# A change to a kernel

A Trainium2 kernel in raw Bass. Each change is traced through the code before it is run; then its result is given, and at the end why.

## The inputs

From the reference program:

~~~python
D_MODEL = 1024
BATCH = 1
SEQ = 256
DEPTH = 2
CHUNK = 64
Q_BLOCK = 128
PLE_DIM = 256
MLA_HEADS = 16
MLA_Q_LORA = D_MODEL // 2
MLA_KV_LORA = D_MODEL // 4
MLA_NOPE = 128
MLA_ROPE = 64
MLA_V = 128
ROPE_THETA = 10000.0
GLA_HEADS = 4
GLA_QK = D_MODEL // 2
GLA_VD = D_MODEL
GLA_DK = GLA_QK // GLA_HEADS
GLA_DV = GLA_VD // GLA_HEADS
GLA_GATE_RANK = 16
GLA_TAU = 16.0
D_FF = 2816
CONV_W = 3
N_MLA = (DEPTH + 1) // 2
N_GLA = DEPTH // 2
DN_ALPHA = (2 * DEPTH) ** 0.25
DN_BETA = (8 * DEPTH) ** -0.25
EPS = 1e-5
NEG_INF = -1e30
N_META = 16
N_A = DEPTH // 2
N_B = DEPTH - N_A
N_HEADS = 8
HEAD_DIM = D_MODEL // N_HEADS
CONV_WIDTH = 3
BLOCK = 128
PAD = (-N_META) % BLOCK
LN_EPS = 1e-5
DEEPNORM_ALPHA = (2 * DEPTH) ** 0.25
DEEPNORM_BETA = (8 * DEPTH) ** -0.25
NEG_INF_2 = -1e30
_drawn_inputs = setup_inputs
def setup_inputs(seed=0):
    out = dict(first_inputs(seed))
    for name, value in second_inputs(seed + 1).items():
        if name != "x":
            out[name + "_2"] = value
    return out
def setup_inputs(seed=0):
    import zlib
    import numpy as np
    out = dict(_drawn_inputs(seed))
    spreads = {}
    factors = {'mla_q_norm': 8.0,
     'mla_kv_norm': 8.0,
     'mla_w_uk': 2.784,
     'gla_b_a': 5.992,
     'gla_o_norm': 33.534,
     'ln1_g': 3.667,
     'ln1_b': 3.928,
     'ln2_g': 3.893,
     'ln2_b': 3.982,
     'ffn_conv_b': 8.0,
     'ple_b_gate': 54.844,
     'f_bias_2': 60.552}
    for name, (base, spread) in spreads.items():
        noise = np.random.default_rng([zlib.crc32(name.encode()), seed]).standard_normal(out[name].shape)
        drawn = base * np.exp(spread * noise) if base else spread * noise
        out[name] = __import__('jax').numpy.asarray(drawn.astype(out[name].dtype))
    for name, factor in factors.items():
        out[name] = (out[name] * factor).astype(out[name].dtype)
    return out
~~~

## The kernel

This version passes the check below. Parts that the changes do not touch are left out, as marked.

~~~python
from contextlib import ExitStack
import numpy as np
import concourse.bass as bass
from concourse import mybir
F32 = mybir.dt.float32
F32R = mybir.dt.float32r
I32 = mybir.dt.int32
ALU = mybir.AluOpType
ACT = mybir.ActivationFunctionType
AX_X = mybir.AxisListType.X
P = 128
D = 1024
KD = D // P
SEQ = 256
META = 16
T = META + SEQ
TOK = slice(META, T)
# ... lines 18 to 26 left out
NEG = -1e30
# ... lines 28 to 46 left out
MLA_MID_BANK = ((1,), (2,), (0, 1), (2,), (0,), (1, 2), (0, 1), (2,), (3,), (0, 1))
MLA_O_BANK = (2, 3, 0, 1)
MLA_HALF = {"qn": 0, "qr": 4, "kn": 6, "v": 8}
def mla_source(half, what, i):
    return 7 + 10 * half + MLA_HALF[what] + i
SOURCE = list(range(7))
for _what, _n in (("qr", 2), ("qn", 4), ("kn", 2), ("v", 2)):
    SOURCE += [mla_source(0, _what, _i) for _i in range(_n)]
SOURCE += [mla_source(1, _what, _i) for _what, _i in MLA_MID]
SOURCE += list(range(27, 43, 2)) + list(range(28, 43, 2))
SOURCE += list(range(43, UNITS))
for _unit, _next in ((109, 43), (218, 152), (407, 475), (119, 124)):
    SOURCE.remove(_unit)
    SOURCE.insert(SOURCE.index(_next), _unit)
LN = {"mla": 0, "ffn0": 1, "gla": 2, "ffn1": 3, "ffn2": 4, "conv": 5, "ffn3": 6, "ffn4": 7, "att": 8, "ffn5": 9}
X_SPLIT = {}
for _i, _s in enumerate(["init", "ln0", "ln1", "ple0", "ln2", "ln3", "ple1", "ln4", "ln5", "ln6", "ln7", "ln8"]):
    X_SPLIT[_s] = 8 * _i
H_SPLIT = {}
_c = 0
for _s, _n in (("mla", 16), ("ffn0", NF), ("gla", 8), ("ffn1", NF), ("ffn2", NF), ("conv", 8),
               ("ffn3", NF), ("ffn4", NF), ("att", 8), ("ffn5", NF)):
    H_SPLIT[_s] = _c
    _c += _n
CONV_FFNS = (0, 1)
# ... lines 72 to 77 stand in the diff
VECS = [("q_norm", 4), ("kv_norm", 2), ("o_norm", 8), ("ln_g", 10 * 8), ("ln_b", 10 * 8),
        ("conv_w", 2 * 3 * 2 * NF), ("conv_b", 2 * 2 * NF), ("ple_b", 2 * 8), ("sconv_w", 3 * 8), ("f_bias", 1)]
COL = {}
NPAR = 0
for _name, _n in VECS:
    COL[_name] = NPAR
    NPAR += _n
CONSTS = [("ident", P), ("suffix", P), ("swap", P), ("chunk_of", 2), ("inv_freq", 1), ("rope_sign", 1), ("one16", 1)]
CCOL = {}
NCON = 0
for _name, _n in CONSTS:
    CCOL[_name] = NCON
    NCON += _n
def token_blocks(cw):
    if cw.start:
        return [(META, P), (META + P, P)]
    return [(0, 96), (88, 96), (176, 96)]
R_EVICTED = (1, 2, 3, 4, 5, 8, 9, 10)
R_SILU = (1, 2, 3, 6, 7, 8, 9, 10)
def sm_at(a):
    return a % 3 if a >= 16 else a % 2
def sum_place(cw):
    return (6, 2 * P) if cw.start else (4, 0)
def ffn_cols(f):
    return slice(0, T) if f in (2, 3) else TOK
def build(nc, stream, xT, metaT, pT, pos, params, consts, causal, wa2, out):
    ctx = ExitStack()
    with ctx:
        def sb(name, shape, dt=F32):
            return ctx.enter_context(nc.sbuf_tensor(name, shape, dt))
        def sem(name):
            return ctx.enter_context(nc.semaphore(name))
# ... lines 110 to 130 left out
        acc1 = sb("acc1", [P, T])
        acc2 = sb("acc2", [P, T])
# ... lines 133 to 155 left out
        sq = view(work, 6016, KD, T)
# ... lines 157 to 205 left out
        g_rstd = view(tmp, 1360, 2, 4)
        vT = view(tmp, 0, 2, T)
        mask_a = view(tmp, 544, 416)
        sm_a = view(tmp, 544, 3, 416)
        pt_a = view(tmp, 1792, 2, 384)
        ptm_a = view(tmp, 2560, 2, SEQ)
        row_mean = cols[:, 20:23]
        row_var = cols[:, 24:27]
        row_c = cols[:, 28:32]
        cq_col = view(cols, 44, 2, 8)
        w_landed = [sem(f"w_landed{i}") for i in range(SLOTS)]
        w_hi_ready = sem("w_hi_ready")
        w_lo_ready = sem("w_lo_ready")
        unit_done = sem("unit_done")
        in_x, in_x_end, in_meta, in_pos, in_par, in_con, in_p, in_causal, in_wa2, out_done = (
            sem(n) for n in ("in_x", "in_x_end", "in_meta", "in_pos", "in_par", "in_con", "in_p", "in_causal", "in_wa2", "out_done"))
        zeroed = sem("zeroed")
        x_hi_ready = sem("x_hi_ready")
        x_split = sem("x_split")
        meta_split = sem("meta_split")
        h_hi_ready = sem("h_hi_ready")
        h_split = sem("h_split")
        act_step = sem("act_step")
        dve_step = sem("dve_step")
# ... lines 230 to 236 stand in the diff
        mean_spread = sem("mean_spread")
        rstd_spread = sem("rstd_spread")
        down_tile = sem("down_tile")
        var_ready = sem("var_ready")
        std_ready = sem("std_ready")
        normed = sem("normed")
        x_ready = sem("x_ready")
        rope_arg = sem("rope_arg")
        rope_tab = sem("rope_tab")
        mla_mask = sem("mla_mask")
        c_copied = sem("c_copied")
        c_sums = sem("c_sums")
        c_pooled = sem("c_pooled")
        c_var = sem("c_var")
        c_std = sem("c_std")
        c_rstd = sem("c_rstd")
        c_spread = sem("c_spread_rstd")
        c_normed = sem("c_normed")
        c_hi = sem("c_hi")
        c_split = sem("c_split")
        kr_swapped = sem("kr_swapped")
        kr_ready = sem("kr_ready")
        q_copied = sem("q_copied")
        qr_copied = sem("qr_copied")
# ... lines 261 to 328 left out
        cols_of = {name: slice(0, T) if name in ("ffn2", "conv", "ffn3") else TOK for name in LN}
        pooled_of = {name: 6 if name == "gla" else 7 for name in LN}
        def each_unit(phase, body, n=None, first=0):
            n = n or dict(PHASES)[phase]
            base = BASE[phase] + first
# ... lines 334 to 337 left out
        def _(sp):
# ... lines 339 to 341 left out
            def load_x(half):
                k = slice(4 * half, 4 * half + 4)
                rows = slice(4 * half * P, (4 * half + 4) * P)
# ... lines 345 to 371 left out
        def _(act):
# ... lines 373 to 378 left out
            steps = [0]
            def link(ins):
                steps[0] += 1
                ins.then_inc(act_step, 1)
                act.wait_ge(act_step, steps[0])
            def squares(k, tiles, cols):
                for n in tiles:
                    act.wait_ge(y_ready, KD * k + n + 1)
                    nc.scalar.activation(sq[:, n, cols], y[:, n, cols], ACT.Square).then_inc(sq_ready, 1)
# ... lines 388 to 394 left out
            def layer_norm(k, cw):
# ... lines 396 to 398 left out
                if k == 9:
                    act.wait_ge(last_spread, 1)
                    nc.scalar.activation(acc1[:, cw], ps[:, 4, 0:SEQ], ACT.Copy).then_inc(last_mean, 1)
                for n in range(KD if k < 9 else 6):
                    act.wait_ge(normed, KD * k + n + 1)
                    if k == LN["ffn4"] and n in (0, 2, 4):
                        act.wait_ge(late_read, n // 2 + 1)
                    elif k == LN["ffn4"] and n == 6:
# ... lines 407 to 413 left out
            def exponentials(a, w0, w1, sm):
                at = 4 * (a % 2)
                act.wait_ge(maxed, a + 1)
                for b, part in ((0, slice(0, w0)), (1, slice(w0, w0 + w1))):
# ... lines 418 to 420 left out
            def ffn(f):
                cw = ffn_cols(f)
                n_cols = cw.stop - cw.start
                conv = f in CONV_FFNS
                def up(u, slot, i, j, r):
                    jb = r // 2
                    if conv:
# ... lines 428 to 436 left out
                                                 ACT.Gelu_apprx_tanh).then_inc(gated, 1)
                    else:
                        hi_next(u)
                        if r % 2 == 0:
                            act.wait_ge(unit_done, u + 1)
                            nc.scalar.activation(f_act[:, jb, 0:n_cols], ps[:, slot, 0:n_cols], ACT.Silu).then_inc(gated, 1)
                    if r % 2 == 1:
                        act.wait_ge(h_ready, f * NF + j + 1)
                        nc.scalar.activation(h_hi[:, bass.ds(j, 1), cw], f_h[:, jb:jb + 1, 0:n_cols],
                                             ACT.Copy).then_inc(h_hi_ready, 1)
                def down(u, slot, i, j, r):
                    hi_next(u)
                warm(ACT.Gelu_apprx_tanh if conv else ACT.Silu)
                for i in range(2 * NF):
                    u = BASE[f"up{f}"] + i
                    up(u, u % BANKS, i, i // 2, i % BANKS)
                    if conv and i == 11:
                        projected(f, 0)
                warm(ACT.Sqrt)
                k = LN[f"ffn{f}"]
                last = BASE[f"down{f}"] + 21
                each_unit(f"down{f}", down, 10)
                squares(k, range(4), cw)
                hi_next(BASE[f"down{f}"] + 10)
                each_unit(f"down{f}", down, 10, 11)
# ... lines 462 to 469 stand in the diff
                    squares(k, (5, 6, 7), cw)
            def projected(l, i):
                act.wait_ge(unit_done, PROJ[l, i] + 1)
                for b in range(2):
                    two = pp[:, 4 * i + 2 * b:4 * i + 2 * b + 2, :].rearrange("p a b -> p (a b)")
                    nc.scalar.activation(two, ps[:, 4 + b, :], ACT.Copy).then_inc(pp_copied, 1)
            def embedding(l):
                u = BASE[f"gate{l}"]
                hi_next(u)
                warm(ACT.Sigmoid)
                for n in range(KD):
                    slot = (u + n) % BANKS
                    act.wait_ge(unit_done, u + n + 1)
                    nc.scalar.activation(f_act[:, n % 2, 0:SEQ], ps[:, slot, 0:SEQ], ACT.Sigmoid,
                                         bias=pcol("ple_b", KD * l + n)).then_inc(sig_ready, 1)
                    if n == 0:
                        projected(l, 1)
                    elif n == 1:
                        hi_next(u + 1)
                    for m in ([n - 1] if 0 < n < KD - 1 else [n - 1, n] if n else []):
                        act.wait_ge(px_ready, KD * l + m + 1)
                        nc.scalar.activation(b_hi[:, m, TOK], x[:, m, TOK], ACT.Copy).then_inc(x_hi_ready, 1)
                    if n >= 2:
                        hi_next(u + n)
# ... lines 494 to 499 left out
            def plain(phase, k, cw, embedded=None):
# ... lines 501 to 504 left out
                for i in range(KD):
# ... lines 506 to 509 left out
                    squares(k, [i], cw)
# ... lines 511 to 580 left out
            for i in range(18):
# ... lines 582 to 585 left out
                if i < 10:
# ... lines 587 to 590 left out
                    elif what == "qn":
                        mla_query(u, n, banks[0])
                    elif what == "kn":
# ... lines 594 to 608 left out
            ffn(0)
            layer_norm(LN["ffn0"], TOK)
# ... lines 611 to 685 left out
            ffn(1)
            layer_norm(LN["ffn1"], TOK)
            embedding(1)
            ffn(2)
            layer_norm(LN["ffn2"], slice(0, T))
# ... lines 691 to 699 left out
            plain("conv_out", LN["conv"], slice(0, T))
            layer_norm(LN["conv"], slice(0, T))
            ffn(3)
            layer_norm(LN["ffn3"], slice(0, T))
# ... lines 704 to 723 left out
            ffn(4)
            layer_norm(LN["ffn4"], TOK)
# ... lines 726 to 748 left out
                    att_mixed(i - 1)
                if 0 <= i < 8:
                    act.wait_ge(turned, a + 1)
                    if i >= 2:
                        act.wait_ge(mixed, a - 1)
                    nc.scalar.activation(pt_a[:, a % 2, :], ps[:, 6 + a % 2, 0:384], ACT.Copy).then_inc(turned_sb, 1)
                    nc.scalar.activation(ptm_a[:, a % 2, :], ps[:, 2 + a % 2, SEQ:512], ACT.Copy).then_inc(turned_sb, 1)
                if 1 <= i < 3:
                    att_mixed(i - 1)
                if 3 <= i < 6:
                    hi_next(BASE["att_o"] + i - 3)
            warm(ACT.Sqrt)
            squares(LN["att"], range(5), TOK)
            u = BASE["att_o"]
            hi_next(u + 3)
            squares(LN["att"], [5], TOK)
            hi_next(u + 4)
            hi_next(u + 5)
            squares(LN["att"], [6], TOK)
            hi_next(u + 6)
            squares(LN["att"], [7], TOK)
            hi_next(u + 7)
            layer_norm(LN["att"], TOK)
            ffn(5)
            layer_norm(LN["ffn5"], TOK)
# ... lines 774 to 791 stand in the diff
                    before = c_sq[:, first, :] if n == first + 1 else acc[:, TOK]
                    ins = nc.gpsimd.tensor_tensor(acc[:, TOK], before, c_sq[:, n, :], ALU.add)
                    ins.then_inc(c_pooled if n == last - 1 else pool_step, 1)
                    if n < last - 1:
# ... lines 796 to 802 stand in the diff
        @block.vector
        def _(dve):
            def lo(u):
                if u < UNITS:
                    dve.wait_ge(w_hi_ready, u + 1)
                    nc.vector.tensor_tensor(w_lo[:, u % SLOTS, :], raw[:, u % SLOTS, :], w_hi[:, u % SLOTS, :].bitcast(F32),
                                            ALU.subtract).then_inc(w_lo_ready, 1)
            def lo_next(u):
                lo(u + AHEAD)
            steps = [0]
            def link(*ins):
                steps[0] += 1
                ins[-1].then_inc(dve_step, 1)
                dve.wait_ge(dve_step, steps[0])
# ... lines 817 to 822 stand in the diff
                mean, spread = row_mean[0:rows, 0:blocks], row_var[0:rows, 0:blocks]
                def summed(bank, base):
                    return ps[0:rows, bank, base:base + blocks * P].rearrange("p (b w) -> p b w", w=P)[:, :, 0]
                dve.wait_ge(stats_ready, k + 1)
                nc.vector.tensor_scalar(mean, summed(6, 0), 1.0 / D, None, ALU.mult).then_inc(mean_ready, 1)
                dve.wait_ge(mean_ready, k + 1)
                link(nc.vector.tensor_tensor(spread, mean, mean, ALU.mult))
                link(nc.vector.scalar_tensor_tensor(spread, summed(*sum_place(cw)), 1.0 / D, spread, ALU.mult, ALU.subtract))
                nc.vector.tensor_scalar(spread, spread, 0.0, EPS, ALU.max, ALU.add).then_inc(var_ready, 1)
                def less_mean(n):
                    steps[0] += 1
                    nc.vector.tensor_tensor(y[:, n, cw], y[:, n, cw], ps[:, 7, 0:n_cols], ALU.subtract).then_inc(dve_step, 1)
                    return steps[0]
                lessened = []
                if not covered:
                    dve.wait_ge(mean_spread, k + 1)
                    lessened.append(less_mean(0))
                dve.wait_ge(std_ready, k + 1)
                nc.vector.reciprocal(spread, spread).then_inc(rstd_ready, 1)
                dve.wait_ge(mean_spread, k + 1)
                for n in range(len(lessened), 2 if covered else 3):
                    lessened.append(less_mean(n))
                dve.wait_ge(rstd_spread, k + 1)
                def scaled(n):
                    if k == 9 and n >= 4:
# ... lines 848 to 852 left out
                def shifted(n):
                    dve.wait_ge(normed, KD * k + n + 1)
                    return nc.vector.tensor_scalar(x[:, n, cw], y[:, n, cw], pcol("ln_b", KD * k + n), None, ALU.add)
# ... lines 856 to 861 left out
                for n in range(KD):
                    if k < 9:
                        dve.wait_ge(x_hi_ready, X_SPLIT[split] + n + 1)
                        nc.vector.scalar_tensor_tensor(a_lo[:, n, cw], y[:, n, cw], pcol("ln_b", KD * k + n),
                                                       a_hi[:, n, cw].bitcast(F32), ALU.add, ALU.subtract).then_inc(x_split, 1)
# ... lines 867 to 875 left out
            def masked(t, first, w0, w1, sm, mask, mla):
                a = first + t
# ... lines 878 to 882 left out
                if mla:
                    link(nc.vector.scalar_tensor_tensor(sm[:, sm_at(a), :], ps[:, bank, 0:w0 + w1], MLA_SCALE, mask,
                                                        ALU.mult, ALU.add))
                else:
                    nc.vector.scalar_tensor_tensor(sm[:, sm_at(a), 0:w0], ps[:, bank, 0:w0],
                                                   cq_col[:, 0, t:t + 1], mask[:, t, 0:w0], ALU.add, ALU.add)
                    link(nc.vector.scalar_tensor_tensor(sm[:, sm_at(a), w0:w0 + w1], ps[:, bank, w0:w0 + w1],
                                                        cq_col[:, 1, t:t + 1], mask[:, t, w0:w0 + w1],
                                                        ALU.add, ALU.add))
# ... lines 892 to 905 left out
            def ffn(f):
                cw = ffn_cols(f)
                n_cols = cw.stop - cw.start
                conv = f in CONV_FFNS
                base = H_SPLIT[f"ffn{f}"]
                def taps(t, jb, slot, i, dve_count):
                    w = COL["conv_w"] + 3 * f * 2 * NF
                    nc.vector.scalar_tensor_tensor(t[:, jb, 1:SEQ], ps[:, slot, 0:SEQ - 1],
                                                   par[:, bass.ds(w + 2 * NF + i, 1)], t[:, jb, 1:SEQ],
                                                   ALU.mult, ALU.add).then_inc(tapped, 1)
                    dve.wait_ge(tapped, dve_count)
                    return nc.vector.scalar_tensor_tensor(t[:, jb, 2:SEQ], ps[:, slot, 0:SEQ - 2],
                                                          par[:, bass.ds(w + i, 1)], t[:, jb, 2:SEQ], ALU.mult, ALU.add)
                def up(u, slot, i, j, r):
                    jb = r // 2
                    if r % 2 == 0:
                        if conv:
# ... lines 923 to 928 left out
                    if conv:
# ... lines 930 to 933 left out
                        nc.vector.tensor_tensor(f_h[:, jb, 0:n_cols], f_tu[:, jb, 0:n_cols], f_act[:, jb, 0:n_cols],
                                                ALU.mult).then_inc(h_ready, 1)
                    else:
                        dve.wait_ge(unit_done, u + 1)
                        nc.vector.scalar_tensor_tensor(f_h[:, jb, 0:n_cols], ps[:, slot, 0:n_cols], 0.5,
                                                       f_act[:, jb, 0:n_cols], ALU.mult, ALU.mult).then_inc(h_ready, 1)
                    lo_next(u)
                    dve.wait_ge(h_hi_ready, base + j + 1)
                    nc.vector.tensor_tensor(h_lo[:, bass.ds(j, 1), cw], f_h[:, jb:jb + 1, 0:n_cols],
                                            h_hi[:, bass.ds(j, 1), cw].bitcast(F32), ALU.subtract).then_inc(h_split, 1)
                def down(u, slot, i, j, r):
                    lo_next(u)
                if f == 4:
                    dve.wait_ge(in_causal, 16)
                for i in range(2 * NF):
                    u = BASE[f"up{f}"] + i
                    up(u, u % BANKS, i, i // 2, i % BANKS)
                    if f == 4 and 8 <= i < 16:
                        head_mask(i - 8)
                    if f == 4 and i == 16:
                        dve.wait_ge(cq_ready, 1)
                        nc.vector.tensor_copy(cq_col.rearrange("p a b -> p (a b)"), ps[:, 4, 0:16]).then_inc(cq_copied, 1)
                def evict(half, n):
                    if n < 3:
                        dve.wait_ge(down_tile, 6 * f + 3 * half + n + 1)
# ... lines 959 to 964 stand in the diff
                lo_next(BASE[f"down{f}"] + 10)
                last = BASE[f"down{f}"] + 21
                if f in COVERED_FFNS:
# ... lines 968 to 974 stand in the diff
                    lo_next(last - 1)
                    evict(1, 1)
                    lo_next(last)
# ... lines 978 to 985 stand in the diff
                nc.vector.tensor_tensor(mask_c[:, t, 144:416], ps[:, 4 + t % 4, 0:T], mask_a[:, 144:416], ALU.add).then_inc(mask_ready, 1)
            def embedding(l):
                u = BASE[f"gate{l}"]
                lo_next(u)
                dve.wait_ge(pp_copied, 4 * (l + 1))
                for n in range(KD):
                    dve.wait_ge(sig_ready, KD * l + n + 1)
                    link(nc.vector.tensor_tensor(f_act[:, n % 2, 0:SEQ], f_act[:, n % 2, 0:SEQ], pp[:, n, :], ALU.mult))
                    nc.vector.tensor_tensor(x[:, n, TOK], x[:, n, TOK], f_act[:, n % 2, 0:SEQ], ALU.add).then_inc(px_ready, 1)
                    if 0 < n < KD - 1:
                        lo_next(u + n)
                    for m in ([n - 1] if 0 < n < KD - 1 else [n - 1, n] if n else []):
                        dve.wait_ge(x_hi_ready, X_SPLIT[f"ple{l}"] + m + 1)
                        nc.vector.tensor_tensor(b_lo[:, m, TOK], x[:, m, TOK], b_hi[:, m, TOK].bitcast(F32),
                                                ALU.subtract).then_inc(x_split, 1)
                lo_next(u + KD - 1)
            def values(n, bank):
                dve.wait_ge(vt_turned, n + 1)
                dve.wait_ge(v_zeroed, 1)
                nc.vector.tensor_copy(v_sh[0:META, 0, n * P:(n + 1) * P], ps[0:META, bank, 0:P]).then_inc(vs_copied, 1)
                nc.vector.tensor_copy(v_sh[:, 1:3, n * P:(n + 1) * P],
                                      ps[:, bank, P:3 * P].rearrange("p (a b) -> p a b", a=2)).then_inc(vs_copied, 1)
            def split_p(l):
                for n in range(2):
# ... lines 1010 to 1042 left out
            link(nc.vector.tensor_scalar(rope_a, cosT, float(1 / TWO_PI), MAGIC, ALU.mult, ALU.add))
            link(nc.vector.tensor_scalar(rope_a, rope_a, -MAGIC, None, ALU.add))
            for part in (6.28125, 1.93500518798828125e-3, float(TWO_PI - 6.28125 - 1.93500518798828125e-3)):
                link(nc.vector.scalar_tensor_tensor(cosT, rope_a, -part, cosT, ALU.mult, ALU.add))
            link(nc.vector.tensor_scalar(sinT, cosT, 3.1415925, -3.1415925, ALU.min, ALU.max))
            link(nc.vector.tensor_scalar(rope_b, cosT, float(np.pi / 2), float(TWO_PI), ALU.is_gt, ALU.mult))
            link(nc.vector.scalar_tensor_tensor(cosT, cosT, float(np.pi / 2), rope_b, ALU.add, ALU.subtract))
# ... lines 1050 to 1064 left out
            nc.vector.tensor_scalar(row_c[:, 0:2], c_summed[:, 0:2], 1.0 / 512, EPS, ALU.mult, ALU.add).then_inc(c_var, 1)
            nc.vector.tensor_scalar(row_c[:, 2:4], c_summed[:, 2:4], 1.0 / 256, EPS, ALU.mult, ALU.add).then_inc(c_var, 1)
# ... lines 1067 to 1086 left out
            nc.vector.tensor_tensor(krm[0:64, 0, :], kr_raw[0:64, :], qr_t[0:64, 0, :], ALU.add).then_inc(kr_ready, 1)
            nc.vector.tensor_tensor(krm[64:P, 1, :], kr_raw[64:P, :], qr_t[64:P, 0, :], ALU.add).then_inc(kr_ready, 1)
            def rope(half, i, bank):
                dve.wait_ge(qr_swapped, 2 * half + i + 1)
                for n in (2 * i, 2 * i + 1):
# ... lines 1092 to 1094 left out
                    nc.vector.tensor_tensor(qr[:, n, :], qr[:, n, :], qr_t[:, n, :], ALU.add).then_inc(qr_ready, 1)
# ... lines 1096 to 1114 left out
            for i in range(18):
# ... lines 1116 to 1122 left out
                if i >= 10:
                    n = i - 10
                    dve.wait_ge(unit_done, BASE["mla_oa"] + n + 1)
                    nc.vector.scalar_tensor_tensor(y[:, n, TOK], x[:, n, TOK], ALPHA, ps[:, MLA_O_BANK[n % 4], 0:SEQ],
                                                   ALU.mult, ALU.add).then_inc(part_ready, 1)
# ... lines 1128 to 1135 left out
            for i in range(8):
                dve.wait_ge(unit_done, u + i + 1)
                dve.wait_ge(part_ready, i + 1)
                nc.vector.tensor_tensor(y[:, i, TOK], y[:, i, TOK], ps[:, MLA_O_BANK[i % 4], 0:SEQ], ALU.add).then_inc(y_ready, 1)
# ... lines 1140 to 1144 left out
            ffn(0)
            layer_norm(LN["ffn0"], TOK, "ln1", True)
# ... lines 1147 to 1159 left out
            def state(c):
# ... lines 1161 to 1163 left out
                for hd in range(4):
# ... lines 1165 to 1167 left out
                    else:
# ... lines 1169 to 1172 left out
                        ins = nc.vector.scalar_tensor_tensor(g_S[c % 2][:, hd, :], g_S[(c - 1) % 2][:, hd, :],
                                                             g_dec[:, hd, c:c + 1], u_ps, ALU.mult, ALU.add)
# ... lines 1175 to 1181 left out
            def head_var(m):
# ... lines 1183 to 1186 left out
                nc.vector.tensor_scalar(g_rstd[:, m, :], g_mv[:, 4 * m:4 * m + 4, 1], EPS, None, ALU.add).then_inc(go_var, 1)
# ... lines 1188 to 1193 left out
            def head_gate(m, t):
                dve.wait_ge(go_turned, m + 1)
                dve.wait_ge(gr_ready, R_SILU[t])
                rows = slice(m * P, (m + 1) * P)
# ... lines 1198 to 1236 left out
            plain("gla_o", LN["gla"], TOK, 1)
            layer_norm(LN["gla"], TOK, "ln2", True)
            ffn(1)
            layer_norm(LN["ffn1"], TOK, "ln3", True)
            embedding(1)
            ffn(2)
            layer_norm(LN["ffn2"], slice(0, T), "ln4")
            for n in range(8):
                u = BASE["conv_in"] + 3 * n
                nb = n % 2
                lo_next(u)
                dve.wait_ge(unit_done, u + 2)
                dve.wait_ge(cg_copied, n + 1)
                link(nc.vector.tensor_tensor(f_tg[:, nb, :], ps[:, (u + 1) % BANKS, 0:T], f_tg[:, nb, :], ALU.mult))
                lo_next(u + 1)
                link(nc.vector.tensor_scalar(f_tu[:, nb, :], f_tg[:, nb, :], pcol("sconv_w", 16 + n), None, ALU.mult))
                link(nc.vector.scalar_tensor_tensor(f_tu[:, nb, 1:T], f_tg[:, nb, 0:T - 1], pcol("sconv_w", 8 + n),
                                                    f_tu[:, nb, 1:T], ALU.mult, ALU.add))
                link(nc.vector.scalar_tensor_tensor(f_tu[:, nb, 2:T], f_tg[:, nb, 0:T - 2], pcol("sconv_w", n),
                                                    f_tu[:, nb, 2:T], ALU.mult, ALU.add))
                dve.wait_ge(unit_done, u + 3)
                nc.vector.tensor_tensor(f_h[:, nb, :], ps[:, (u + 2) % BANKS, 0:T], f_tu[:, nb, :], ALU.mult).then_inc(hc_ready, 1)
                lo_next(u + 2)
                dve.wait_ge(h_hi_ready, H_SPLIT["conv"] + n + 1)
# ... lines 1261 to 1266 stand in the diff
            nc.vector.memset(v_sh[:, 0, :], 0.0).then_inc(v_zeroed, 1)
            nc.vector.memset(neg_c, 0.0).then_inc(v_zeroed, 1)
            for n in range(8):
                lo_next(BASE["kv_k"] + n)
            for n in range(7):
                lo_next(BASE["kv_v"] + n)
                if n > 0:
                    values(n - 1, 4 + (n - 1) % 2)
            values(6, 4)
            lo_next(BASE["kv_f"])
            dve.wait_ge(f_ln, 1)
            dve.wait_ge(f_logit, 1)
            dve.wait_ge(v_zeroed, 2)
            nc.vector.memset(f_one[0:8, :], 1.0)
            link(nc.vector.scalar_tensor_tensor(f_z[0:8, :], f_z[0:8, :], 0.0, f_t[0:8, :], ALU.min, ALU.subtract))
            link(nc.vector.tensor_tensor_scan(cum_c[0:8, :], f_one[0:8, :], f_z[0:8, :], 0.0, ALU.mult, ALU.add))
            nc.vector.tensor_scalar(neg_c[0:8, :], cum_c[0:8, :], -1.0, None, ALU.mult).then_inc(c_ready, 1)
            ffn(4)
            layer_norm(LN["ffn4"], TOK, "ln7", True)
            lo_next(BASE["att_q"])
            dve.wait_ge(cq_copied, 1)
            for i in range(-2, 9):
                if i + 2 < 8:
                    masked(i + 2, 16, 144, 272, sm_a, mask_c, False)
# ... lines 1291 to 1296 left out
                if i == -1:
                    values(7, 7)
# ... lines 1299 to 1301 left out
            for i in range(4):
                dve.wait_ge(unit_done, u + 2 * (i // 2) + 2)
                nc.vector.scalar_tensor_tensor(y[:, i, TOK], x[:, i, TOK], ALPHA, ps[:, i // 2, (i % 2) * SEQ:(i % 2 + 1) * SEQ],
                                               ALU.mult, ALU.add).then_inc(y_ready, 1)
# ... lines 1306 to 1311 left out
            ffn(5)
            layer_norm(LN["ffn5"], TOK, None)
        @block.tensor
        def _(pe):
            def three(dst, wh, wl, xh, xl, first, last):
                nc.tensor.matmul(dst, wh, xh, start=first, stop=False, skip_group_check=True)
                nc.tensor.matmul(dst, wh, xl, start=False, stop=False, skip_group_check=True)
                return nc.tensor.matmul(dst, wl, xh, start=False, stop=last, skip_group_check=True)
# ... lines 1320 to 1337 left out
                    for u in range(base, base + n_units):
                        dst, (wh, wl) = ps[:, u % BANKS, 0:cw.stop - cw.start], tile(u, k)
                        nc.tensor.matmul(dst, wh, src_hi[:, k, cw], start=k == 0, stop=False, skip_group_check=True)
                        nc.tensor.matmul(dst, wl, src_hi[:, k, cw], start=False, stop=False, skip_group_check=True)
                    pe.wait_ge(split, count + k + 1)
                    for u in range(base, base + n_units):
                        dst, (wh, wl) = ps[:, u % BANKS, 0:cw.stop - cw.start], tile(u, k)
                        ins = nc.tensor.matmul(dst, wh, src_lo[:, k, cw], start=False, stop=k == KD - 1, skip_group_check=True)
                        if k == KD - 1:
                            ins.then_inc(unit_done, 1)
            def stream_product(phase, cw, src_hi, src_lo, x_stage, n_units=3):
                opening(phase, cw, src_hi, src_lo, x_hi_ready, x_split, X_SPLIT[x_stage], n_units)
                for i in range(n_units, dict(PHASES)[phase]):
                    u = BASE[phase] + i
                    if phase in ("gate0", "gate1") and i == 4:
                        pe.wait_ge(sig_ready, KD * int(phase[-1]) + 1)
                    whole(cw, src_hi, src_lo)(u, u % BANKS, i, i // 2, i % BANKS)
            def sums(k, cw, pooled, squares_last=False):
                blocks = token_blocks(cw)
                rows = blocks[0][1]
                n_ones = P // 2 if rows < P else P
                def column(which, src, first=False, last=False):
                    bank, base = ((6, 0), sum_place(cw))[which]
                    for j, (at, _) in enumerate(blocks):
                        ins = nc.tensor.matmul(ps[0:rows, bank, base + j * P:base + j * P + n_ones], src[:, at:at + rows], ones[:, 0:n_ones],
# ... lines 1363 to 1373 stand in the diff
                for n in range(pooled, KD):
                    pe.wait_ge(y_ready, KD * k + n + 1)
                    column(0, y[:, n, :], values_late and n == pooled, n == KD - 1 and not values_late)
                    if n == KD - 1 and values_late:
                        pooled_values(False, True)
                    if n == KD - 1 and not squares_last:
                        pooled_squares()
                    pe.wait_ge(sq_ready, KD * k + n + 1)
                    ins = column(1, sq[:, n, :], False, n == KD - 1 and not squares_last)
                if squares_last:
                    ins = pooled_squares()
                ins.then_inc(stats_ready, 1)
            def spread(k, cw, bank, row, ready, done):
                blocks = token_blocks(cw)
                rows = blocks[0][1]
                pe.wait_ge(ready, k + 1)
                for j, (at, _) in enumerate(blocks):
                    ins = nc.tensor.transpose(ps[:, bank, at - cw.start:at - cw.start + rows],
                                              row[0:rows, j:j + 1].to_broadcast([rows, P]), ident[0:rows, 0:rows])
                ins.then_inc(done, 1)
            def stats(k, cw, pooled):
                sums(k, cw, pooled)
                keep_busy(1)
                spread(k, cw, 7, row_mean, mean_ready, mean_spread)
                if k == 9:
# ... lines 1399 to 1402 left out
            def stats_over(k, part, squares_last, pooled=7):
                sums(k, TOK, pooled, squares_last)
# ... lines 1405 to 1439 left out
            def ffn(f, src_hi, src_lo, x_stage, n_units=3):
                cw = ffn_cols(f)
                n_cols = cw.stop - cw.start
                base = H_SPLIT[f"ffn{f}"]
# ... lines 1444 to 1490 left out
            def wide(phase, cw, k, h_count, n_units):
                opening(phase, cw, h_hi, h_lo, h_hi_ready, h_split, h_count - KD, n_units)
                for i in range(n_units, 8):
                    u = BASE[phase] + i
                    if i >= 4:
                        pe.wait_ge(y_ready, KD * k + i - 3)
# ... lines 1497 to 1512 left out
            for at, acc in ((0, acc1), (2, acc2)):
                pe.wait_ge(c_pooled, at // 2 + 1)
                for b, (tokens, _) in enumerate(token_blocks(TOK)):
                    ins = nc.tensor.matmul(ps[:, 6, (at + b) * P:(at + b + 1) * P], acc[:, tokens:tokens + P], ones[:, :],
# ... lines 1517 to 1558 left out
            def mla_value(u, banks):
                pe.wait_ge(w_lo_ready, u + 1)
                for m in range(2):
                    tokens = slice(META + m * P, META + (m + 1) * P)
                    for k in range(2):
                        w = slice(512 * k, 512 * k + 512)
# ... lines 1565 to 1567 left out
            def mla_scores(t):
# ... lines 1569 to 1571 left out
                for b, at, width in blocks:
                    for odd in range(2):
                        rows = slice(64 * odd, 64 * odd + 64)
# ... lines 1575 to 1592 left out
            def mla_mix(t):
# ... lines 1594 to 1596 left out
                v = slice((t % 8) * P, (t % 8 + 1) * P)
# ... lines 1598 to 1630 left out
            for i in range(18):
# ... lines 1632 to 1646 left out
                elif i == 1:
# ... lines 1648 to 1650 left out
                elif i == 2:
# ... lines 1652 to 1654 left out
                elif i == 3:
                    pe.wait_ge(qr_copied, 4)
                    mla_query(u, 2)
                elif i == 4:
                    pe.wait_ge(k_copied, 5)
                    mla_query(u, 0)
                elif i == 5:
# ... lines 1662 to 1666 left out
                elif i == 6:
# ... lines 1668 to 1670 left out
                elif i == 7:
                    pe.wait_ge(v_copied, 6)
                    mla_query(u, 2)
                elif i == 8:
                    pe.wait_ge(qr_ready, 8)
                    mla_query(u, 3)
                elif i == 9:
                    pe.wait_ge(k_copied, 8)
                    mla_value(u, (0, 1))
                else:
# ... lines 1681 to 1684 left out
                    elif n == 1:
                        pe.wait_ge(q_copied, 8)
                    elif n == 2:
                        pe.wait_ge(v_copied, 7)
                    elif n == 3:
# ... lines 1690 to 1703 left out
            pe.wait_ge(h_split, H_SPLIT["ffn0"])
            for n in range(8):
                if n < 4:
                    pe.wait_ge(part_ready, n + 5)
                else:
                    pe.wait_ge(y_ready, KD * LN["mla"] + n - 3)
                mla_out(BASE["mla_ob"] + n, 1, MLA_O_BANK[n % 4])
            stats_over(LN["mla"], projection(0, 0), False)
            ffn(0, a_hi, a_lo, "ln0")
            stats_over(LN["ffn0"], projection(0, 1), True)
# ... lines 1714 to 1716 left out
            def by_token(phase, i, first_bank):
                u = BASE[phase] + i
                pe.wait_ge(w_lo_ready, u + 1)
                for kk in range(2):
# ... lines 1721 to 1723 left out
                    for m in range(2):
                        tokens = slice(META + m * P, META + (m + 1) * P)
                        w = slice(512 * kk, 512 * kk + 512)
# ... lines 1727 to 1756 left out
            def update(m):
                if m == 1:
                    pe.wait_ge(state_ready, 1)
                for hd in range(4):
                    for half in range(2):
                        rows = slice(CHUNK * half, CHUNK * (half + 1))
# ... lines 1763 to 1767 left out
            def read_state(m):
                pe.wait_ge(state_ready, 2 * m + 2)
                for hd in range(4):
                    for half in range(2):
                        rows = slice(CHUNK * half, CHUNK * (half + 1))
                        tokens = slice(CHUNK * (2 * m + half), CHUNK * (2 * m + half + 1))
# ... lines 1774 to 1814 left out
            wide("gla_o", TOK, LN["gla"], H_SPLIT["ffn1"], 3)
            stats_over(LN["gla"], projection(1, 0), True, 6)
            ffn(1, a_hi, a_lo, "ln2")
            stats_over(LN["ffn1"], projection(1, 1), True)
            stream_product("gate1", TOK, a_hi, a_lo, "ln3")
            pe.wait_ge(meta_lo, 1)
            ffn(2, b_hi, b_lo, "ple1", 2)
            stats(LN["ffn2"], slice(0, T), 7)
            stream_product("conv_in", slice(0, T), a_hi, a_lo, "ln4")
            wide("conv_out", slice(0, T), LN["conv"], H_SPLIT["ffn3"], 2)
            stats(LN["conv"], slice(0, T), 7)
            ffn(3, a_hi, a_lo, "ln5")
            stats(LN["ffn3"], slice(0, T), 7)
            stream_product("kv_k", slice(0, T), a_hi, a_lo, "ln6")
            def turn_values(n, bank):
# ... lines 1830 to 1832 left out
                for at, first, rows in ((0, 0, META), (P, META, P), (2 * P, META + P, P)):
                    ins = nc.tensor.transpose(ps[0:rows, bank, at:at + P], vT[:, n % 2, first:first + rows], ident)
                ins.then_inc(vt_turned, 1)
            for n in range(7):
                u = BASE["kv_v"] + n
                whole(slice(0, T), a_hi, a_lo)(u, u % BANKS, n, n // 2, n % BANKS)
# ... lines 1839 to 1841 left out
            whole(slice(0, T), a_hi, a_lo)(u, u % BANKS, 0, 0, 0)
            turn_values(6, 4)
            pe.wait_ge(vs_copied, 14)
            ffn(4, a_hi, a_lo, "ln6")
            stats_over(LN["ffn4"], late_values, True)
# ... lines 1847 to 1875 left out
            def att_turn(t):
# ... lines 1877 to 1886 left out
                for at, src in ((0, p0[:, META:META + P]), (P, p1[:, META:META + P]), (2 * P, p1[:, META + P:T])):
                    nc.tensor.transpose(ps[:, 6 + a % 2, at:at + P], src, ident)
                for at, src in ((SEQ, p0[:, 0:P]), (SEQ + P, p1[:, 0:P])):
                    ins = nc.tensor.transpose(ps[:, 2 + a % 2, at:at + P], src, ident)
                ins.then_inc(turned, 1)
            def att_mix(t):
                a = 16 + t
                v = slice(t * P, (t + 1) * P)
# ... lines 1895 to 1912 left out
            for i in range(-2, 9):
# ... lines 1914 to 1919 left out
                elif i >= 3:
# ... lines 1921 to 1936 left out
            ffn(5, a_hi, a_lo, "ln8")
# ... lines 1938 to 1941 left out
def _units(tiles):
    return tiles.reshape(-1, 8, P, P).transpose(0, 2, 1, 3).reshape(-1, P, UNIT)
# ... lines 1944 to 1948 left out
def _mla_units(i):
# ... lines 1950 to 1954 left out
    for half in (slice(0, 8), slice(8, 16)):
        wide = slice(half.start * P, half.stop * P)
# ... lines 1957 to 2013 left out
def _constants():
# ... lines 2015 to 2027 left out
    first = np.where(np.arange(META + P)[None, :] <= META + q, 0.0, NEG)
    second = np.where(np.arange(T)[None, :] <= META + P + q, 0.0, NEG)
    return c, np.concatenate([first, second], axis=1).astype(np.float32)
def kernel(**inputs):
# ... lines 2032 to 2038 left out
    arrays = {
        "stream": np.concatenate(list(_stream(i)), axis=0),
# ... lines 2041 to 2056 left out
~~~

## The check

Each version is built for the chip and then run in the instruction-level simulator with its race detector on. The run must end, and the outputs must be finite and agree with the reference within bounds. A version can fail by a data race, a semaphore race, a deadlock, NaN or inf, wrong values, a read of memory that it has not written, or a refusal by the build. The simulator fills memory that was never written with NaN and refuses most reads of bytes that still belong to an earlier tile. The race detector takes semaphore waits and drains, with what follows from them, as order. Queue order serves between TensorE's matmuls and transposes, except in the row-tile case below; on another engine it does not order a compute instruction's write after an earlier compute instruction's read, whatever the distance. It also counts as data races, when nothing orders them, two engines on one PSUM bank and 32-partition quadrant, reads included; two matmuls from different row tiles of one tiling mode into one bank and quadrant; and two Pool instructions in which different Q7 cores both read or both write the same 16 partitions, the cores being counted from each operand's start partition. A wait on an engine's compute instruction covers its earlier compute instructions. Most reads of SBUF or PSUM bytes last written under another tensor's name are refused, padding included.

## Change 1, to the kernel above

~~~diff
--- before.py
+++ after.py
@@ -72,6 +72,7 @@
 COVERED_FFNS = (0, 1, 4)
 PROJ = {(l, i): BASE[f"proj{l}{'ab'[i]}"] for l in range(2) for i in range(2)}
 GLA_A_BANK = 5
+DVE_VALUES = {LN["ffn0"]: 6, LN["ffn1"]: 6, LN["ffn2"]: 7, LN["conv"]: 7, LN["ffn3"]: 7, LN["ffn4"]: 6}
 UPDATE_BANK = (4, 6, 4, 2)
 ATT_Q_BANK = (0, 1, 2, 0, 1, 0, 1, 0)
 ATT_O_BANK = {4: 4, 5: 5, 6: 2, 7: 3}
@@ -230,7 +231,9 @@
         pool_step = sem("pool_step")
         y_ready = sem("y_ready")
         sq_ready = sem("sq_ready")
-        sums_ready = sem("sums_ready")
+        values_summed = sem("values_summed")
+        squares_summed = sem("squares_summed")
+        values_pooled = sem("values_pooled")
         stats_ready = sem("stats_ready")
         mean_ready = sem("mean_ready")
         rstd_ready = sem("rstd_ready")
@@ -462,8 +465,9 @@
                 if f in COVERED_FFNS:
                     squares(k, [4], cw)
                     hi_next(last)
-                    squares(k, (5, 6, 7), cw)
+                    squares(k, [5], cw)
                     hi_next(last + 1)
+                    squares(k, (6, 7), cw)
                 else:
                     squares(k, [4], cw)
                     hi_next(last)
@@ -774,18 +778,28 @@
         @block.gpsimd
         def _(pool):
             steps = [0]
-            def sums(k, tiles, cw):
+            def sums(k, tiles, cw, values):
                 for n in range(1, tiles):
                     pool.wait_ge(y_ready, KD * k + n + 1)
+                    if n < values:
+                        first = y[:, 0, cw] if n == 1 else acc1[:, cw]
+                        ins = nc.gpsimd.tensor_tensor(acc1[:, cw], first, y[:, n, cw], ALU.add)
+                        if n < values - 1:
+                            steps[0] += 1
+                            ins.then_inc(pool_step, 1)
+                        elif k in DVE_VALUES:
+                            ins.then_inc(values_pooled, 1)
+                        else:
+                            ins.then_inc(values_summed, 1)
                     pool.wait_ge(sq_ready, KD * k + n + 1)
-                    last = n == tiles - 1
-                    for acc, src in ((acc1, y), (acc2, sq)):
-                        first = src[:, 0, cw] if n == 1 else acc[:, cw]
-                        ins = nc.gpsimd.tensor_tensor(acc[:, cw], first, src[:, n, cw], ALU.add)
-                        ins.then_inc(sums_ready if last else pool_step, 1)
-                    if not last:
-                        steps[0] += 2
+                    first = sq[:, 0, cw] if n == 1 else acc2[:, cw]
+                    ins = nc.gpsimd.tensor_tensor(acc2[:, cw], first, sq[:, n, cw], ALU.add)
+                    if n < tiles - 1:
+                        steps[0] += 1
+                        ins.then_inc(pool_step, 1)
                         pool.wait_ge(pool_step, steps[0])
+                    else:
+                        ins.then_inc(squares_summed, 1)
             for acc, first, last in ((acc1, 0, 4), (acc2, 4, 6)):
                 for n in range(first + 1, last):
                     pool.wait_ge(c_copied, 2 * n + 2)
@@ -796,7 +810,7 @@
                         steps[0] += 1
                         pool.wait_ge(pool_step, steps[0])
             for name, k in LN.items():
-                sums(k, pooled_of[name], cols_of[name])
+                sums(k, pooled_of[name], cols_of[name], DVE_VALUES[k] if k in DVE_VALUES else pooled_of[name])
             pool.wait_ge(last_mean, 1)
             for n in range(4, KD):
                 nc.gpsimd.tensor_tensor(y[:, n, TOK], y[:, n, TOK], acc1[:, TOK], ALU.subtract).then_inc(last_less, 1)
@@ -817,6 +831,10 @@
             def residual(k, n, bank, cw):
                 nc.vector.scalar_tensor_tensor(y[:, n, cw], x[:, n, cw], ALPHA, ps[:, bank, 0:cw.stop - cw.start],
                                                ALU.mult, ALU.add).then_inc(y_ready, 1)
+            def add_values(k, n, cw):
+                dve.wait_ge(values_pooled, list(DVE_VALUES).index(k) + 1)
+                dve.wait_ge(y_ready, KD * k + n + 1)
+                nc.vector.tensor_tensor(acc1[:, cw], acc1[:, cw], y[:, n, cw], ALU.add).then_inc(values_summed, 1)
             def layer_norm(k, cw, split, covered=False):
                 n_cols = cw.stop - cw.start
                 blocks, rows = len(token_blocks(cw)), token_blocks(cw)[0][1]
@@ -959,6 +977,7 @@
                     else:
                         dve.wait_ge(unit_done, BASE[f"down{f}"] + 11 * half + 11)
                     residual(LN[f"ffn{f}"], 4 * half + n, 4 * (1 - half) + n, cw)
+                k = LN[f"ffn{f}"]
                 each_unit(f"down{f}", down, 10)
                 for n in range(4):
                     evict(0, n)
@@ -968,7 +987,9 @@
                     each_unit(f"down{f}", down, 10, 11)
                     evict(1, 0)
                     evict(1, 1)
+                    lo_next(last)
                     evict(1, 2)
+                    add_values(k, 6, cw)
                 else:
                     each_unit(f"down{f}", down, 9, 11)
                     evict(1, 0)
@@ -978,8 +999,9 @@
                     evict(1, 2)
                 evict(1, 3)
                 if f in COVERED_FFNS:
-                    lo_next(last)
                     lo_next(last + 1)
+                elif k in DVE_VALUES:
+                    add_values(k, 7, cw)
             def head_mask(t):
                 dve.wait_ge(q_spread, t + 1)
                 nc.vector.tensor_tensor(mask_c[:, t, 0:144], ps[:, 4 + t % 4, 0:144], mask_a[:, 0:144], ALU.add)
@@ -1261,6 +1283,7 @@
                 nc.vector.tensor_tensor(h_lo[:, n, :], f_h[:, nb, :], h_hi[:, n, :].bitcast(F32),
                                         ALU.subtract).then_inc(h_split, 1)
             plain("conv_out", LN["conv"], slice(0, T))
+            add_values(LN["conv"], 7, slice(0, T))
             layer_norm(LN["conv"], slice(0, T), "ln5")
             ffn(3)
             layer_norm(LN["ffn3"], slice(0, T), "ln6")
@@ -1363,11 +1386,18 @@
                                                start=first and j == 0, stop=last, skip_group_check=True)
                     return ins
                 def pooled_squares():
-                    pe.wait_ge(sums_ready, 2 * k + 2)
+                    pe.wait_ge(squares_summed, k + 1)
                     return column(1, acc2, sum_place(cw)[0] != 6, squares_last)
                 def pooled_values(first, last):
-                    pe.wait_ge(sums_ready, 2 * k + 1)
+                    pe.wait_ge(values_summed, k + 1)
                     column(0, acc1, first, last)
+                if k in DVE_VALUES and DVE_VALUES[k] == 7:
+                    pooled_squares()
+                    pooled_values(True, True)
+                    pe.wait_ge(sq_ready, KD * k + KD)
+                    ins = column(1, sq[:, KD - 1, :], False, True)
+                    ins.then_inc(stats_ready, 1)
+                    return
                 values_late = squares_last and pooled == 6
                 if not values_late:
                     pooled_values(True, False)
~~~

### Trace

1. Hunks, in order.
- `DVE_VALUES` gives a tile count of 6 to LN 1, 3, 7 and 7 to LN 4, 5, 6.
- `sums_ready` becomes `values_summed`, `squares_summed`, `values_pooled`.
- ACT: in covered FFNs `hi_next(last + 1)` moves before `squares(k, (6, 7), cw)`.
- Pool `sums`: value adds into `acc1` stop at `values`; the final increments are split; the call passes the count.
- DVE: new `add_values` adds one `y` tile into `acc1`.
- DVE ffn: `k`; `lo_next(last)` moves before `evict(1, 2)`; `add_values(k, 6, cw)` or `add_values(k, 7, cw)` is added.
- DVE: `add_values(LN["conv"], 7, ...)` after `plain`.
- PE `sums`: new waits, and a branch for count 7 (banks 4 and 6).

2. Pool, LN 1 (tiles 7, values 6). n=1 writes `acc1` and `acc2`, each increments `pool_step`, steps grow by 2 and the wait covers both. n=3 is alike. At n=5, `n < values - 1` is false, so the value add increments `values_pooled`; the square adds one to `pool_step`, steps grow by 1, the wait matches. At n=6 there is no value add; the square reads `acc2` finished by that wait and increments `squares_summed`.
With values 7 (LN 4), n=5 adds 2 and n=6 gives `values_pooled` and `squares_summed`. GLA (6, 6) ends both at n=5, with `values_summed` and `squares_summed`. Every step count agrees with its increments.

3. Are the totals right on `values_summed`? LN 0 comes from Pool (1), 1 from DVE (2), 2 from Pool (3), 3 to 7 from DVE (4 to 8), 8 and 9 from Pool (9, 10). PE waits `k + 1` each time. Could a Pool increment and a DVE one meet the same wait? The DVE add for LN 1 follows LN 0's `dve.wait_ge(stats_ready, k + 1)`, which PE increments after its wait for 1. Pool's add for LN 2 needs LN 2's `y_ready`, issued by DVE after LN 1's wait on `stats_ready`. The increments alternate in a fixed order.
`values_pooled` goes 1 to 6 for k = 1, 3, 4, 5, 6, 7, and `list(DVE_VALUES).index(k) + 1` gives the same numbers. `squares_summed` rises once per LN.

4. Does each statistic hold all eight tiles once? LN 1, 3, 7: Pool 0 to 5, DVE 6, then the PE loop `range(7, 8)` adds `y[:, 7]`; squares are Pool 0 to 6 plus `sq[:, 7]`. LN 4, 5, 6: Pool 0 to 6, DVE 7, one `pooled_values(True, True)`; squares are 0 to 6 plus `sq[:, KD - 1]`. Each is counted once.

5. Flags in the count-7 branch. These three use `slice(0, T)`, so `sum_place` gives bank 4. `column(1, acc2, True, False)` starts bank 4 at j=0; blocks j=1, 2 have disjoint columns whose bits are clear, and the Trainium skill on PSUM says such matmuls overwrite. Bank 6 gets its own start. The closing `column(1, sq[:, KD - 1, :], False, True)` accumulates in bank 4. No start falls between into bank 4, so the sums survive.

6. Can bank 4 now be written too early? Formerly its first write came after `y_ready` reached 8k+8; now it comes after `squares_summed`, which only implies tiles 0 to 6. Is tile 7 evicted from bank 4? In ffn2 and ffn3 tile 7 is half 1, n=3: bank `4 * (1 - half) + n` = 3. Tile 0 was in bank 4, and its read is covered by later `y_ready` waits. For conv the slot is `u % BANKS`; `wide` waits `y_ready, KD * k + i - 3` from i=4 on, reuse after four, and `projected` reads banks 4 and 5 while units stream. So BANKS is 4 and conv_out lies in banks 0 to 3. Bank 6 is written after `values_summed`, after all evictions. No collision arises on bank 4.

7. `acc1` now has DVE among its users. DVE reads and rewrites it after `values_pooled`; PE reads it after `values_summed`; the next Pool write at n=1 waits for the next LN's `y_ready`, which DVE issues after `stats_ready`. That orders PE's read and DVE's access. The LN 9 ACT write to `acc1` waits `last_spread`, long after PE's read. Later `less_mean` overwrites the `y` tile read by `add_values`: queue order on DVE would not serve, but add → `values_summed` → PE → `stats_ready` → DVE wait does. The add's own input is guarded by `dve.wait_ge(y_ready, KD * k + n + 1)`.

8. Does the covered `add_values(k, 6, cw)` before `evict(1, 3)` close a cycle? Pool's n=5 value add needs `y_ready` 8k+6, from `evict(1, 1)`, and the n=4 square, `sq_ready` 8k+5. ACT gives that with `squares(k, [4], cw)`, before `hi_next(last)`. Nothing there needs tile 6 or 7. For count 7, n=6 needs `y_ready` 8k+7 and `sq_ready` 8k+6; tile 7 is evicted already, and ACT squares 5 after its `y_ready`. No cycle.

9. Moved weight splits. `lo(last + AHEAD)` waits `w_hi_ready`; ACT's `hi_next(last)` comes after square 4, which depends on `evict(1, 0)`, earlier on DVE. Order stays last, then last+1, on both engines. `hi_next(last + 1)` now precedes squares 6 and 7. Does it wait for a PE unit behind the sums? The bodies of `hi` and the values of AHEAD and SLOTS are left out. If its slot were that of unit last+1 itself, issued after `sums`, it would hang. But then the old version, which passes, would also have hung, with ACT stalled before `layer_norm`; a read-ahead shorter than the slot count needs only unit `last` or earlier, and PE finishes those without half-1 evictions. Nothing printed shows a cycle.

10. Legality. `add_values` is a `tensor_tensor` with two SBUF inputs and an SBUF output, all from partition 0, so the different-quadrant hazard on VectorE does not apply. `acc1[:, cw]` was written by Pool over the same `cw`, under the same name. The new `k` in DVE `ffn` shadows nothing printed. No printed line uses `sums_ready` any more; the omitted lines cannot be checked.

11. Weighing. Counts, flags, orders and lifetimes all close. The riskiest new access is the bank-4 square column issued before tile 7 is known evicted; the closing line is `residual(LN[f"ffn{f}"], 4 * half + n, 4 * (1 - half) + n, cw)`, with `wide`'s four-bank reuse for conv. What remains uncertain is the unseen slot wait in `hi`. The forecast is that the version will pass.

Verdict before the run: it passes the check (chance of passing: 86 in 100).

### Result

The version passed the check. It also gave the right result on a Trainium2 chip.

## Why change 1 passed

A near version deadlocked:

~~~text
DeadlockException: Deadlock detected!
simulate(): machine quiescent with 56 timeline(s) still parked — deadlock:
  core 0 I-15852: parked on SemWait { wait: SyncWait { sync_type: semaphore, id: 131, ant_name: Some("values_summed"), wait_mode: sem_ge_imm, wait_value: Some(5), wait_reg: None }, receive_overhead_ns: 29 }
  core 0 I-2796: parked on SemWait { wait: SyncWait { sync_type: semaphore, id: 140, ant_name: Some("var_ready"), wait_mode: sem_ge_imm, wait_value: Some(5), wait_reg: None }, receive_overhead_ns: 8 }
[cut]
~~~

From that version to this one:

~~~diff
--- before.py
+++ after.py
@@ -73,5 +73,5 @@
 PROJ = {(l, i): BASE[f"proj{l}{'ab'[i]}"] for l in range(2) for i in range(2)}
 GLA_A_BANK = 5
-DVE_VALUES = {LN["ffn0"]: 6, LN["ffn1"]: 6, LN["ffn4"]: 6, LN["ffn2"]: 7, LN["conv"]: 7, LN["ffn3"]: 7}
+DVE_VALUES = {LN["ffn0"]: 6, LN["ffn1"]: 6, LN["ffn2"]: 7, LN["conv"]: 7, LN["ffn3"]: 7, LN["ffn4"]: 6}
 UPDATE_BANK = (4, 6, 4, 2)
 ATT_Q_BANK = (0, 1, 2, 0, 1, 0, 1, 0)
~~~

The easiest place to break is the count that `add_values` waits for: `dve.wait_ge(values_pooled, list(DVE_VALUES).index(k) + 1)`. It takes the target from the order in which the dictionary is written, while Pool increments `values_pooled` in the order of `for name, k in LN.items()`. The code's rule is that these orders must agree.

Here the keys stand for LN 1, 3, 4, 5, 6, 7, so the targets are 1 to 6, and Pool's increments arrive in that order.

The near version put `LN["ffn4"]` third. At ffn2 (LN 4) the target became 4. Pool had incremented only for LN 1, 3 and 4, giving 3, and its next increment needs the `y_ready` of the conv LN, which DVE issues after this wait. DVE therefore stops, and the fifth `values_summed` is never given: three came from Pool or DVE for LN 0 to 2 and one from DVE for LN 3.

The message shows `values_summed` parked at 5, which is `pe.wait_ge(values_summed, k + 1)` with k = 4. `var_ready` parked at 5 is the same layer norm, likely on ScalarE. The DVE wait itself is not in the printed part of the message. The only lines that differ are the dictionary's.

The trace in hindsight. The forecast was right. Step 3 decided it: it listed the six `values_pooled` increments for k = 1, 3, 4, 5, 6, 7 and found that the index expression "gives the same numbers". That is the exact property the near version lacks, though the final step named the bank-4 column as the riskiest access instead.

Step 9 rested on the left-out body of `hi` and on AHEAD and SLOTS; the completed run settles that the moved weight splits close no cycle. Step 6 inferred BANKS as 4, since its definition is left out; the pass shows no bank conflict in the simulator. Step 10's open doubt about unseen uses of `sums_ready` is settled by the build.

To carry over. When a semaphore target is computed from the position of a key in a dictionary, write out the key order beside the order in which the producer increments, and compare them at the first key that differs.
